# A change to a kernel

A Trainium2 kernel in raw Bass. Each change is traced through the code before it is run; then its result is given, and at the end why.

## The inputs

From the reference program:

~~~python
D_MODEL = 1024
BATCH = 1
SEQ = 512
DEPTH = 2
MIX_WIDTH = D_MODEL
SGU_CHUNK = 128
SGU_WIDTH = MIX_WIDTH // 2
SGU_GROUPS = 4
SGU_GROUP_DIM = SGU_WIDTH // SGU_GROUPS
ATT_WIDTH = MIX_WIDTH - SGU_WIDTH
ATT_HEAD_DIM = 64
ATT_HEADS = ATT_WIDTH // ATT_HEAD_DIM
IDX_HEADS = 4
IDX_HEAD_DIM = 64
TOPK_MAX = 256
ROPE_THETA = 500000.0
ROPE_FRACTION = 4
D_FF = 2816
Q_BLOCK = 128
RMS_EPS = 1e-6
N_MOD = 9
OFF_SGU_U = 0
OFF_SGU_V = OFF_SGU_U + SGU_WIDTH
OFF_Q = OFF_SGU_V + SGU_WIDTH
OFF_K = OFF_Q + ATT_WIDTH
OFF_V = OFF_K + ATT_WIDTH
OFF_IQ = OFF_V + ATT_WIDTH
OFF_IK = OFF_IQ + IDX_HEADS * IDX_HEAD_DIM
OFF_IW = OFF_IK + IDX_HEAD_DIM
PROJ_WIDTH = OFF_IW + IDX_HEADS
DEPTH_2 = 1
MEM_LEN = 256
HEAD_DIM = 64
LRU_WIDTH = D_MODEL // 2
LRU_BLOCKS = 8
LRU_BLOCK_W = LRU_WIDTH // LRU_BLOCKS
CONV_W = 4
LRU_C = 8.0
MOBA_HEADS = 4
MOBA_WIDTH = MOBA_HEADS * HEAD_DIM
MOBA_BLOCK = 256
MOBA_TOPK = 3
Q_CHUNK = 128
MEM_HEADS = 4
MEM_WIDTH = MEM_HEADS * HEAD_DIM
def setup_inputs(seed=0):
    out = dict(first_inputs(seed))
    for name, value in second_inputs(seed + 1).items():
        if name != "x":
            out[name + "_2"] = value
    return out
def setup_inputs(seed=0):
    import zlib
    import numpy as np
    out = dict(_drawn_inputs(seed))
    spreads = {}
    factors = {'ada_b': 2.798,
     'norm_ffn1': 8.0,
     'norm_mix': 5.538,
     'sgu_b': 8.0,
     'norm_ffn2': 8.0,
     'ffn1_norm_2': 6.474,
     'mix_norm_2': 4.797,
     'mem_norm_2': 8.0,
     'lru_conv_b_2': 10.167,
     'lru_a_b_2': 64.0,
     'lru_x_b_2': 45.988,
     'moba_q_norm_2': 27.766,
     'moba_k_norm_2': 24.904,
     'mem_q_norm_2': 8.0,
     'mem_k_norm_2': 8.0,
     'ffn2_norm_2': 21.596}
    for name, (base, spread) in spreads.items():
        noise = np.random.default_rng([zlib.crc32(name.encode()), seed]).standard_normal(out[name].shape)
        drawn = base * np.exp(spread * noise) if base else spread * noise
        out[name] = __import__('jax').numpy.asarray(drawn.astype(out[name].dtype))
    for name, factor in factors.items():
        out[name] = (out[name] * factor).astype(out[name].dtype)
    return out
~~~

## The kernel

This version passes the check below. Parts that the changes do not touch are left out, as marked.

~~~python
import numpy as np
import concourse.bass as bass
from concourse import mybir
from concourse.alu_op_type import AluOpType as ALU
F32 = mybir.dt.float32
F32R = mybir.dt.float32r
I32 = mybir.dt.int32
ACT = mybir.ActivationFunctionType
AX = mybir.AxisListType
P = 128
D = 1024
T = 512
TT = T // P
KD = D // P
DFF = 2816
LAYERS = 2
COLS = 256
FT = DFF // P
FT_A = 12
FT_B = FT - FT_A
UNIT = KD * COLS
UNIT_A = FT_A * COLS
UNIT_B = FT_B * COLS
# ... lines 24 to 26 left out
OUT_UNITS = D // COLS
FFN_UNITS = IN_UNITS + 2 * OUT_UNITS
N_MOD = 9
HD = 64
HEADS = 8
IDX_HEADS = 4
TOPK = T // 4
EPS = 1e-6
# ... lines 35 to 40 left out
L_FFN2 = L_MIX + MIX1_PROJ + OUT_UNITS
# ... lines 42 to 44 left out
S_FFN2 = S_MIX + MIX2_PROJ + OUT_UNITS
# ... lines 46 to 61 left out
def memory(nc):
# ... lines 63 to 72 left out
    m.wraw = at("wraw", 96 * K, [2, UNIT_A])
    m.wH = at("wH", 120 * K, [2, UNIT_A], F32R)
    m.wL = at("wL", 144 * K, [2, UNIT_A], F32R)
    m.mod_big = at("mod_big", 48 * K, [4, 4, D])
# ... lines 77 to 85 left out
    spare = UNIT * 4
    m.other = [at(f"other{j}", 96 * K + j * UNIT_A * 4 + spare, [2, T]) for j in range(2)]
    m.lowA = [at(f"lowA{j}", 120 * K + j * UNIT_A * 4 + spare, [2, T], F32R) for j in range(2)]
    m.lowB = [at(f"lowB{j}", 144 * K + j * UNIT_A * 4 + spare, [2, T], F32R) for j in range(2)]
# ... lines 90 to 92 left out
    m.memkL = at("memkL", 144 * K + UNIT_A * 4 + spare, [2, 256], F32R)
# ... lines 94 to 96 left out
    m.mem = at("mem", 72 * K, [KD, 256])
# ... lines 98 to 111 left out
    m.sq = at("sq", g + 8 * K, [2, T])
    m.acc = at("acc", g + 12 * K, [T])
# ... lines 114 to 126 left out
    m.mod_w = at("mod_w", a, [MOD_SLOTS, D])
    m.c = at("c", a + 8 * K, [D])
# ... lines 129 to 155 left out
    m.warm = small("warm", [P], F32R)
# ... lines 157 to 173 left out
    m.one = m.ones[:, 0:1]
    m.bank = [nc.alloc_psum_tensor(f"bank{i}", [P, 512], F32) for i in range(8)]
# ... lines 176 to 178 left out
def sp_units(sp, m, s, src, u0, n, size):
    with sp.Fori(0, n // 2) as i:
        for j in range(2):
            sp.wait_ge(s.low, u0 + 2 * i + j + 1)
            sp.dma_start(m.wraw[:, j, 0:size], src(2 * i + j)).then_inc(s.full[j], 16)
def sp_unit(sp, m, s, src, u, size):
    sp.wait_ge(s.low, u + 1)
    sp.dma_start(m.wraw[:, u % 2, 0:size], src).then_inc(s.full[u % 2], 16)
def pool_low(pool, nc, m, s, u0, n, size):
    with pool.Fori(0, n // 2) as i:
        for j in range(2):
            pool.wait_ge(s.high, u0 + 2 * i + j + 1)
            nc.gpsimd.tensor_tensor(m.wL[:, j, 0:size], m.wraw[:, j, 0:size], f(m.wH[:, j, 0:size]), ALU.subtract)\
                .then_inc(s.low, 1)
def pool_unit(pool, nc, m, s, j):
    return nc.gpsimd.tensor_tensor(m.wL[:, j, 0:UNIT], m.wraw[:, j, 0:UNIT], f(m.wH[:, j, 0:UNIT]), ALU.subtract)
def act_high(act, nc, m, s, u, j, pair, size):
    act.wait_ge(s.full[j], 16 * (pair + 1))
    act.wait_ge(s.mm, 2 * u + 2)
    nc.scalar.activation(m.wH[:, j, 0:size], m.wraw[:, j, 0:size], ACT.Copy).then_inc(s.high, 1)
def act_next(act, nc, m, s, u, size):
    if size:
        act_high(act, nc, m, s, u + 2, u % 2, (u + 2) // 2, size)
def keep_warm(nc, m, bank, n):
    for _ in range(n):
        nc.tensor.matmul(m.bank[bank][:], m.warm[:], m.warm[:].unsqueeze(1).to_broadcast([P, TT, P]), start=True, stop=True)
# ... lines 205 to 207 left out
    return nc.tensor.matmul(out, a[1], b[0], start=False, stop=last)
def pe_tiles(pe, nc, m, s, u, slot, banks, right, rows, waits=None, by_row=False):
    pe.wait_ge(s.low, u + 3)
    order = [(k, j) for k in range(rows) for j in range(2)] if by_row else [(k, j) for j in range(2) for k in range(rows)]
    for n, (k, j) in enumerate(order):
        if waits and j == 0:
            waits(k)
        at = k * COLS + j * P
        w = m.wH[:, slot, at:at + P], m.wL[:, slot, at:at + P]
        mm = pe_3(nc, banks[j], w, right(k), k == 0, k == rows - 1)
        if k == rows - 1:
            mm.then_inc(s.mm, 1)
def pe_rows(pe, nc, m, s, u, left, outs):
    pe.wait_ge(s.low, u + 3)
    for tt, out in enumerate(outs):
        for k in range(KD):
            hi, lo = left(k)
            w = [x[:, u % 2, k * COLS:(k + 1) * COLS] for x in (m.wH, m.wL)]
            mm = pe_3(nc, out, (hi[:, tt * P:(tt + 1) * P], lo[:, tt * P:(tt + 1) * P]), w, k == 0, k == KD - 1)
# ... lines 227 to 264 stand in the diff
        act.wait_ge(s.var, self.n + 1)
        nc.scalar.activation(m.nr[:, 0:tt], m.nv[:, 0:tt], ACT.Sqrt).then_inc(s.rt, 1)
    def pe_spread(self, pe, nc, m, s):
        pe.wait_ge(s.dg, self.n + 1)
        for tt in range(self.tokens // P):
# ... lines 270 to 276 stand in the diff
        if 8 * self.a + k >= 4:
            dve.wait_ge(s.hl, 8 * self.a + k - 3)
        w = self.tokens
        nc.vector.scalar_tensor_tensor(out=m.t[:, k % 4, 0:w], in0=self.src(m)[:, k], scalar=scale(k), in1=m.bank[7][:, 0:w],
                                       op0=ALU.mult, op1=ALU.mult).then_inc(s.tt, 1)
    def dve_low(self, dve, nc, m, s, k, hL, hH, shift):
        dve.wait_ge(s.hh, 8 * self.a + k + 1)
        t = m.t[:, k % 4, 0:self.tokens]
        if shift:
            nc.vector.scalar_tensor_tensor(out=hL, in0=t, scalar=shift(k), in1=f(hH), op0=ALU.add, op1=ALU.subtract)\
                .then_inc(s.hl, 1)
        else:
            nc.vector.tensor_tensor(hL, t, f(hH), ALU.subtract).then_inc(s.hl, 1)
    def dve_apply(self, dve, nc, m, s, hH, hL, scale, shift=None):
        self.dve_scale(dve, nc, m, s, 0, scale)
        self.dve_scale(dve, nc, m, s, 1, scale)
        for k in range(KD):
            self.dve_low(dve, nc, m, s, k, hL(k), hH(k), shift)
            if k + 2 < KD:
                self.dve_scale(dve, nc, m, s, k + 2, scale)
    def act_apply(self, act, nc, m, s, hH, shift=None):
        for k in range(KD):
# ... lines 299 to 305 stand in the diff
    dve.drain()
    nc.vector.scalar_tensor_tensor(out=t, in0=r, scalar=-0.5, in1=r, op0=ALU.mult, op1=ALU.mult)
    dve.drain()
    nc.vector.tensor_tensor(t, t, v, ALU.mult)
    dve.drain()
    return nc.vector.scalar_tensor_tensor(out=r, in0=t, scalar=1.5, in1=r, op0=ALU.add, op1=ALU.mult)
class Ffn:
    def __init__(self, n, u0, y0, norm, after, ahead):
        self.n, self.u0, self.y0, self.norm, self.after, self.ahead = n, u0, y0, norm, after, ahead
        self.ua, self.ub = u0 + IN_A, u0 + IN_A + OUT_UNITS
        self.uc = self.ub + IN_B
        self.f0 = FT * n
    def pe_group(self, pe, nc, m, s, u, f, waits=None):
        h = lambda k: (m.hH[:, k], m.hL[:, k])
        pe.wait_ge(s.silu, f + 2)
        pe_tiles(pe, nc, m, s, u, 0, [m.bank[0][:], m.bank[1][:]], h, KD, waits, by_row=waits is not None)
        pe.wait_ge(s.ufree, f + 2)
        pe_tiles(pe, nc, m, s, u + 1, 1, [m.bank[2][:], m.bank[3][:]], h, KD)
    def pe_out(self, pe, nc, m, s, u, rows, g0, y):
# ... lines 325 to 328 left out
        with pe.Fori(0, OUT_UNITS // 2) as i:
# ... lines 330 to 332 left out
    def pe(self, pe, nc, m, s):
# ... lines 334 to 336 left out
        with pe.Fori(1, IN_A // 2) as i:
            self.pe_group(pe, nc, m, s, self.u0 + 2 * i, self.f0 + 2 * i)
        self.pe_out(pe, nc, m, s, self.ua, FT_A, self.f0, self.y0)
        with pe.Fori(0, IN_B // 2) as i:
            self.pe_group(pe, nc, m, s, self.ub + 2 * i, self.f0 + FT_A + 2 * i)
        self.pe_out(pe, nc, m, s, self.uc, FT_B, self.f0 + FT_A, self.y0 + KD)
    def act_group(self, act, nc, m, s, u, pair, f, size):
        for j in range(2):
            act.wait_ge(s.mm, 4 + 2 * u + j + 1)
            act.wait_ge(s.ufree, f + j + 1)
            nc.scalar.activation(m.sg[:, j], m.bank[j][:], ACT.Silu).then_inc(s.silu, 1)
        act_high(act, nc, m, s, u + 2, 0, pair + 1, size)
        act_high(act, nc, m, s, u + 3, 1, pair + 1, size)
    def act(self, act, nc, m, s):
        for u, n, f, after in ((self.u0, IN_A, self.f0, UNIT_A), (self.ub, IN_B, self.f0 + FT_A, UNIT_B)):
            with act.Fori(0, n // 2 - 1) as i:
                self.act_group(act, nc, m, s, u + 2 * i, u // 2 + i, f + 2 * i, UNIT)
            last = n - 2
            self.act_group(act, nc, m, s, u + last, (u + last) // 2, f + last, after)
# ... lines 356 to 365 stand in the diff
            dve.wait_ge(s.silu, 2 + f0 + j + 1)
            dve.wait_ge(s.mm, 4 + 2 * u + 2 + j + 1)
            nc.vector.tensor_tensor(m.gut[:, j], m.sg[:, j], m.bank[2 + j][:], ALU.mult).then_inc(s.ufree, 1)
            dve.drain()
            nc.vector.tensor_copy(m.guH[:, tile + j], m.gut[:, j])
            dve.drain()
            nc.vector.tensor_tensor(m.guL[:, tile + j], m.gut[:, j], f(m.guH[:, tile + j]), ALU.subtract).then_inc(s.gu, 1)
    def dve(self, dve, nc, m, s, gate, mod=None, half_gate=None):
        if not mod:
            with dve.Fori(0, IN_A // 2) as i:
                self.dve_group(dve, nc, m, s, self.u0 + 2 * i, self.f0 + 2 * i, 2 * i)
        else:
            with dve.Fori(0, IN_A // 4) as i:
                for g in range(2):
                    mod.dve_half(dve, nc, m, s, mod.in_a, i, g)
                    self.dve_group(dve, nc, m, s, self.u0 + 4 * i + 2 * g, self.f0 + 4 * i + 2 * g, 4 * i + 2 * g)
                mod.dve_take(dve, nc, m, mod.in_a + i)
        if half_gate is not None:
            dve_half_gate(dve, nc, m, half_gate)
        dve_update(dve, nc, m, s, self.ua, gate)
        if mod and mod.in_b is not None:
# ... lines 387 to 399 left out
        dve_update(dve, nc, m, s, self.uc, gate, self.after)
    def sp(self, sp, m, s, w_in, w_a, w_b, mod=None):
        def two(u, src, at):
            for j in range(2):
                sp.wait_ge(s.low, u + at + j + 1)
                sp.dma_start(m.wraw[:, j, 0:UNIT], src(at + j)).then_inc(s.full[j], 16)
        def chunks(u, src, n, first, then):
            two(u, src, 0)
            with sp.Fori(0, n - 1) as i:
                two(u, src, 4 * i + 2)
                mod.sp_half(sp, m, s, first, i, 0)
                two(u, src, 4 * i + 4)
                mod.sp_half(sp, m, s, first, i, 1)
            two(u, src, 4 * n - 2)
# ... lines 414 to 416 left out
        if mod:
            chunks(self.u0, w_in, IN_A // 4, mod.in_a, lambda: sp_units(sp, m, s, w_a, self.ua, 2, UNIT_A))
            sp_units(sp, m, s, lambda i: w_a(2 + i), self.ua + 2, OUT_UNITS - 2, UNIT_A)
        else:
            sp_units(sp, m, s, w_in, self.u0, IN_A, UNIT)
            sp_units(sp, m, s, w_a, self.ua, OUT_UNITS, UNIT_A)
        if mod and mod.in_b is not None:
            last = lambda: sp_units(sp, m, s, lambda i: w_in(IN_UNITS - 2 + i), self.uc - 2, 2, UNIT)
            chunks(self.ub, lambda i: w_in(IN_A + i), IN_B // 4, mod.in_b, last)
            sp_units(sp, m, s, w_b, self.uc, 2, UNIT_B)
            mod.sp_half(sp, m, s, mod.in_b, IN_B // 4, 0)
            mod.sp_half(sp, m, s, mod.in_b, IN_B // 4, 1)
            sp_units(sp, m, s, lambda i: w_b(2 + i), self.uc + 2, OUT_UNITS - 2, UNIT_B)
        else:
            sp_units(sp, m, s, lambda i: w_in(IN_A + i), self.ub, IN_B, UNIT)
            sp_units(sp, m, s, w_b, self.uc, OUT_UNITS, UNIT_B)
def dve_half_gate(dve, nc, m, chunk):
    dve.drain()
    nc.vector.tensor_scalar(m.gate[:], m.mod[:, chunk * KD:(chunk + 1) * KD], 0.5, None, ALU.mult)
    dve.drain()
def dve_update(dve, nc, m, s, u, gate, after=None):
    dve.drain()
    for d in range(KD):
# ... lines 440 to 447 stand in the diff
        self.w, self.in_a, self.in_b = w, in_a, in_b
    def sp_half(self, sp, m, s, first, i, g):
        for k in range(4):
            n = KD * first + 4 * g + k
            sp.wait_ge(s.mod_used, KD * i + n + 1)
            sp.dma_start(m.mod_w[:, k % 2], self.w[first + i, 4 * g + k]).then_inc(s.mod_full[k % 2], 16)
    def dve_half(self, dve, nc, m, s, first, i, g):
        dve.drain()
        for k in range(4):
            dve.wait_ge(s.mod_full[k % 2], 16 * (4 * (first + i) + 2 * g + k // 2 + 1))
            mod_sum(nc, m, m.mod_w[:, k % 2], 4 * g + k).then_inc(s.mod_used, 1)
    def dve_take(self, dve, nc, m, c):
        at = c * KD
        dve.drain()
        nc.vector.tensor_tensor(m.mod[:, bass.ds(at + 2 * KD, KD)], m.red[:], m.mod_b[:, bass.ds(at, KD)], ALU.add)
        dve.drain()
def mod_sum(nc, m, w, k):
    return nc.vector.tensor_tensor_reduce(out=w, in0=w, in1=m.c[:], scale=1.0, scalar=0.0, op0=ALU.mult, op1=ALU.add,
                                          accum_out=m.red[:, k:k + 1])
WARM = (2, 1, 1, 0)
class Attention:
    N = TT * HEADS
    def __init__(self, head, value, parts):
        self.head, self.value, self.parts = head, value, parts
# ... lines 472 to 475 left out
    def of(self, n):
        q, k, mask, tiles = self.head(n % HEADS, n // HEADS)
        return q, k, mask, tiles * P, tiles
    def pe(self, pe, nc, m, s):
        def scores(n):
# ... lines 481 to 485 left out
            keep_warm(nc, m, 2 + n % 3, WARM[n // HEADS])
            pe_3(nc, m.bank[2 + n % 3][:, 0:w], q, k, True, True).then_inc(s.sc, 1)
        def turn(n):
            _, _, _, w, tiles = self.of(n)
# ... lines 490 to 492 left out
            for b in range(tiles):
                mm = nc.tensor.transpose(m.bank[5 + n % 3][:, b * P:(b + 1) * P], m.p[:, n % 3, b * P:(b + 1) * P], m.ident)
            mm.then_inc(s.tr, 1)
        def product(n):
            i, h = n // HEADS, n % HEADS
            _, _, _, w, tiles = self.of(n)
# ... lines 499 to 501 left out
            for b in range(tiles):
                mm = nc.tensor.matmul(m.bank[i % 2][:, h * HD:(h + 1) * HD], m.pT[:, n % 3, b * P:(b + 1) * P],
                                      self.value(h, b), start=(b == 0), stop=(b == tiles - 1))
            mm.then_inc(s.av, 1)
        def out(n):
            if n % HEADS == HEADS - 1:
                i = n // HEADS
                pe.wait_ge(s.on, i + 1)
                for d in range(4):
                    mm = nc.tensor.transpose(m.bank[i % 2][:, d * P:(d + 1) * P], m.bn[:, i % 2, d * P:(d + 1) * P], m.ident)
                mm.then_inc(s.bt, 1)
        for n in range(self.N + 4):
            self.steps(n, (0, scores), (1, turn), (2, product), (4, out))
    def dve(self, dve, nc, m, s, premask=None):
        def mask(n):
# ... lines 517 to 522 left out
            nc.vector.tensor_tensor_reduce(out=m.sm[:, n % 3, 0:w], in0=m.bank[2 + n % 3][:, 0:w], in1=mask,
                                           scale=-(HD ** -0.5), scalar=BIG, op0=ALU.add, op1=ALU.min,
# ... lines 525 to 576 left out
class Projections:
    def __init__(self, m, u0, ev0, a):
        self.m, self.u0, self.ev0, self.a = m, u0, ev0, a
# ... lines 580 to 587 left out
    def pe_tiles(self, pe, nc, s, n, waits=None):
        pe_tiles(pe, nc, self.m, s, self.u0 + n, n % 2, self.banks(pe, s, n), self.h, KD, waits,
                 by_row=waits is not None)
    def pe_rows(self, pe, nc, s, n):
        banks = self.banks(pe, s, n)
        outs = [banks[tt // 2][:, (tt % 2) * COLS:(tt % 2 + 1) * COLS] for tt in range(TT)]
        pe_rows(pe, nc, self.m, s, self.u0 + n, self.h, outs)
    def take(self, act, nc, s, n, outs, func=ACT.Copy):
        act_next(act, nc, self.m, s, self.u0 + n, UNIT)
        for j, (out, bank) in enumerate(outs):
            act.wait_ge(s.mm, 4 + 2 * (self.u0 + n) + j + 1)
# ... lines 599 to 605 left out
class Mix1:
    def __init__(self, m, u0, y0, norm, after):
        self.m, self.u0, self.y0, self.norm, self.after = m, u0, y0, norm, after
        self.index = [(i, h) for i in range(1, TT) for h in range(IDX_HEADS)]
        def head(h, i):
            m = self.m
            return ((pair(m.qH, h, i * P, P), low_pair(m.lowA, h, i * P, P)),
                    (pair(m.kH, h, 0, (i + 1) * P), low_pair(m.lowB, h, 0, (i + 1) * P)),
                    m.masks[:, ALIBI_AT[i]:ALIBI_AT[i] + (i + 1) * P], i + 1)
        self.attention = Attention(head, lambda h, b: self.m.v[:, b, h * HD:(h + 1) * HD],
                                   lambda h: 4 + h // 2 + 1)
    def pe(self, pe, nc, m, s):
        u0 = self.u0
        proj = Projections(m, u0, 0, self.norm.a)
        h, tiles, rows = proj.h, (lambda n: proj.pe_tiles(pe, nc, s, n)), (lambda n: proj.pe_rows(pe, nc, s, n))
        proj.pe_tiles(pe, nc, s, 0, lambda k: proj.pe_first(pe, s, k))
        tiles(1)
        pe.wait_ge(s.ev, 2)
        for tt in range(TT):
            mm = nc.tensor.transpose(m.bank[7][:, tt * IDX_HEADS:(tt + 1) * IDX_HEADS], m.rl[0:IDX_HEADS, 0, tt * P:(tt + 1) * P],
                                     m.ident[0:IDX_HEADS, 0:IDX_HEADS])
        mm.then_inc(s.wt, 1)
# ... lines 628 to 638 left out
        tiles(4)
        tiles(5)
        pe.wait_ge(s.sgw, 1)
        pe.wait_ge(s.relu, len(self.index))
        for g in range(4):
            for c in range(TT):
                nc.tensor.matmul(m.bank[4 + g][:, c * P:(c + 1) * P], m.ones[0:1, :], m.sgub[0:1, g], start=True, stop=False)
                mm = nc.tensor.matmul(m.bank[4 + g][:, c * P:(c + 1) * P], m.va[:, c, g * P:(g + 1) * P], m.sguT[:, g],
                                      start=False, stop=True)
            mm.then_inc(s.sgu, 1)
        for n in range(6, 10):
            tiles(n)
# ... lines 651 to 655 left out
        pe_mixed_out(pe, nc, m, s, u0 + MIX1_PROJ, self.y0)
# ... lines 657 to 665 left out
    def act(self, act, nc, m, s):
# ... lines 667 to 692 left out
        act_mixed_out(act, nc, m, s, u0 + MIX1_PROJ, self.after)
    def dve(self, dve, nc, m, s, gate):
        def rotate(x, other, out):
# ... lines 696 to 699 left out
            return nc.vector.tensor_tensor(out, m.ra[:], m.rb[:], ALU.add)
# ... lines 701 to 707 left out
        for n, (i, hh) in enumerate(self.index):
# ... lines 709 to 713 left out
            else:
                nc.vector.scalar_tensor_tensor(out=score[i], in0=m.rl[:, n % 2, 0:(i + 1) * P], scalar=w, in1=score[i],
                                               op0=ALU.mult, op1=ALU.add).then_inc(s.lacc, 1)
# ... lines 717 to 741 left out
        dve_update(dve, nc, m, s, self.u0 + MIX1_PROJ, gate, self.after)
class Mix2:
    SUMS = (6, 7, 0, 1, 2, 3, 4, 5)
    CHAIN = 8
    def __init__(self, m, u0, y0, norm, after):
        self.m, self.u0, self.y0, self.norm, self.after = m, u0, y0, norm, after
        def head(h, i):
            m = self.m
            if h < 4:
                return ((pair(m.qH, h, i * P, P), low_pair(m.lowA, h, i * P, P)),
                        (pair(m.qH, h + 4, 0, (i + 1) * P), low_pair(m.lowA, h + 4, 0, (i + 1) * P)),
                        m.mdh[:, h % 2, 0:(i + 1) * P], i + 1)
            return ((pair(m.cqH, h - 4, i * P, P), pair(m.lowB[0], h - 4, i * P, P)),
                    (pair(m.memkH, h - 4, 0, 256), pair(m.memkL, h - 4, 0, 256)), m.none[:], 2)
        def value(h, b):
            return self.m.mv[:, b, h * HD:(h + 1) * HD] if h < 4 else self.m.memv[:, b, (h - 4) * HD:(h - 3) * HD]
        self.attention = Attention(head, value, lambda h: 3 + h // 2 if h < 4 else 7 + (h - 4) // 2)
# ... lines 759 to 764 left out
    def act_spread(self, act, nc, m, s, r):
        _, tiles, at = self.chain(r)
# ... lines 767 to 770 left out
        nc.scalar.activation(m.rx[:, r % 2, 0:tiles * P].rearrange("p (t e) -> p t e", e=HD),
                             m.hr[:, at:at + 2 * tiles].unsqueeze(2).to_broadcast([P, 2 * tiles, HD]), ACT.Copy)\
# ... lines 773 to 786 left out
    def pe(self, pe, nc, m, s):
        proj = Projections(m, self.u0, 4, self.norm.a)
        proj.pe_tiles(pe, nc, s, 0, lambda k: proj.pe_first(pe, s, k))
        def head_sums(at):
            for n in (at, at + 1):
                _, tiles, col = self.chain(self.SUMS[n])
                pe.wait_ge(s.hsq, n + 1)
                for tt in range(tiles):
                    mm = nc.tensor.matmul(m.bank[4][:, col + 2 * tt:col + 2 * tt + 2], m.hs[:, n % 2, tt * P:(tt + 1) * P],
                                          m.sel, start=True, stop=True)
                mm.then_inc(s.hss, 1)
        def spread(r):
# ... lines 799 to 801 left out
            for tt in range(self.chain(r)[1]):
                mm = nc.tensor.transpose(m.bank[5 + r % 3][:, tt * P:(tt + 1) * P], m.rx[:, r % 2, tt * P:(tt + 1) * P],
                                         m.ident)
            mm.then_inc(s.hx, 1)
# ... lines 806 to 831 left out
        pe_mixed_out(pe, nc, m, s, self.u0 + MIX2_PROJ, self.y0)
    def act(self, act, nc, m, s):
        proj = Projections(m, self.u0, 4, self.norm.a)
        ig = self.input_gate
        def squares(at):
            for n in (at, at + 1):
                x, tiles, _ = self.chain(self.SUMS[n])
                if n >= 2:
                    act.wait_ge(s.hss, n - 1)
                nc.scalar.activation(m.hs[:, n % 2, 0:tiles * P], x, ACT.Square).then_inc(s.hsq, 1)
# ... lines 842 to 887 left out
        act_mixed_out(act, nc, m, s, self.u0 + MIX2_PROJ, self.after)
    def input_gate(self, c):
        return self.m.ig3[:, c] if c < 3 else self.m.ig1[:, 0]
    def dve(self, dve, nc, m, s):
        vec = lambda at: m.vec[:, at:at + 1]
        for c in range(4):
            dve.wait_ge(s.ev, 4 + c + 1)
            nc.vector.tensor_scalar(m.xb[:, c], m.lx[:, c], vec(V_CONVW + 12 + c), vec(V_CONVB + c), ALU.mult, ALU.add)
            for back in range(1, 4):
                dve.drain()
                mm = nc.vector.scalar_tensor_tensor(out=m.xb[:, c, back:], in0=m.lx[:, c, 0:T - back],
                                                    scalar=vec(V_CONVW + 4 * (3 - back) + c), in1=m.xb[:, c, back:],
                                                    op0=ALU.mult, op1=ALU.add)
            mm.then_inc(s.xb, 1)
        for c in range(4):
# ... lines 903 to 906 left out
            nc.vector.scalar_tensor_tensor(out=m.rg[:, c], in0=m.la[:], scalar=1.0, in1=m.rg[:, c], op0=ALU.add,
                                           op1=ALU.mult).then_inc(s.m2, 1)
            if c == 0:
                dve.wait_ge(s.hss, self.CHAIN)
                nc.vector.tensor_scalar(m.hv[:], m.bank[4][:, 0:56], 1.0 / HD, EPS, ALU.mult, ALU.add).then_inc(s.hvar, 1)
        newton(dve, nc, s.hrt, 1, m.hv[:], m.hr[:], m.ht[:]).then_inc(s.hn, 1)
        def normalize(r):
            x, tiles, _ = self.chain(r)
# ... lines 915 to 917 left out
            nc.vector.scalar_tensor_tensor(out=self.normalized(r), in0=x, scalar=vec(V_GAINS + r // 2),
                                           in1=m.bank[5 + r % 3][:, 0:tiles * P], op0=ALU.mult, op1=ALU.mult)\
                .then_inc(s.hq, 1)
        def recur(c):
# ... lines 922 to 928 left out
            nc.vector.tensor_tensor_scan(m.lb[:], m.lx[:, c], m.la[:], 0.0, ALU.mult, ALU.add)
# ... lines 930 to 948 left out
        dve_update(dve, nc, m, s, self.u0 + MIX2_PROJ, lambda d: 1.0, self.after)
    def pool_masks(self, pool, nc, m, s, tiles):
        for i in tiles:
# ... lines 952 to 960 left out
def dve_decay_rates(dve, nc, m, s):
    lam, (size, e, z, z2, minus, rate) = m.vec[:, V_LAM:V_LAM + 4], [m.sp[:, j] for j in range(6)]
    nc.vector.scalar_tensor_tensor(out=size, in0=lam, scalar=-1.0, in1=lam, op0=ALU.mult, op1=ALU.max).then_inc(s.lam, 1)
    dve.wait_ge(s.elam, 1)
    nc.vector.tensor_scalar(z, e, 2.0, None, ALU.add)
# ... lines 966 to 972 left out
    for n in range(15, 0, -2):
# ... lines 974 to 976 left out
        nc.vector.tensor_scalar(rate, rate, 1.0 / n, None, ALU.add)
    nc.vector.tensor_scalar(size, lam, -1.0, 0.0, ALU.mult, ALU.max)
    dve.drain()
    nc.vector.scalar_tensor_tensor(out=rate, in0=rate, scalar=2.0, in1=z, op0=ALU.mult, op1=ALU.mult)
    dve.drain()
    nc.vector.tensor_tensor(rate, rate, size, ALU.add)
    dve.drain()
    nc.vector.tensor_scalar(minus, rate, -8.0, None, ALU.mult)
    nc.vector.tensor_scalar(rate, rate, 8.0, None, ALU.mult).then_inc(s.c8, 1)
def sp_swap(sp, others, x, tiles, sem):
    half = HD // 8
    for lo in (0, HD):
        for e in range(2):
            to, of = lo + half * e, lo + half * (1 - e)
            for j, other in enumerate(others):
                n = min(tiles - 2 * j, tiles // len(others) + tiles % 2)
                sp.dma_start(other[to:to + half, 0:n], x[of:of + half, 2 * j:2 * j + n]).then_inc(sem, 16)
def pe_mixed_out(pe, nc, m, s, u, y0):
    pe.wait_ge(s.cl, TT)
    cat = lambda k: (m.guH[:, k], m.guL[:, k])
# ... lines 997 to 1007 stand in the diff
    def new(name):
        s.all.append(nc.alloc_semaphore(f"{tag}_{name}"))
        return s.all[-1]
    s.full = [new("full0"), new("full1")]
    s.high = new("high")
    s.low = new("low")
    s.mm = new("mm")
    s.silu = new("silu")
    s.ufree = new("ufree")
    s.gu = new("gu")
    s.y = new("y")
    s.sq = new("sq")
    s.acc = new("acc")
    s.ss = new("ss")
    s.var = new("var")
    s.rt = new("rt")
    s.dg = new("dg")
    s.spread = new("spread")
    s.tt = new("tt")
# ... lines 1027 to 1058 left out
    else:
# ... lines 1060 to 1062 left out
        s.mem = new("mem")
# ... lines 1064 to 1071 left out
        s.mult = new("mult")
# ... lines 1073 to 1083 left out
def setup_block(nc, m, a):
# ... lines 1085 to 1089 left out
    s.sq = nc.alloc_semaphore("i_sq")
    s.acc = nc.alloc_semaphore("i_acc")
    first = Norm(None, 0, None)
# ... lines 1093 to 1096 left out
    with nc.Block() as block:
# ... lines 1098 to 1108 left out
        def _(dve):
# ... lines 1110 to 1113 left out
            nc.vector.tensor_copy(m.warm[:], m.ident)
# ... lines 1115 to 1118 left out
            nc.vector.tensor_scalar(m.turn[:], m.ang[:], float(1 / (2 * np.pi)), MAGIC, ALU.mult, ALU.add)
            dve.drain()
            nc.vector.tensor_scalar(m.turn[:], m.turn[:], -MAGIC, None, ALU.add)
            for part in TWO_PI_PARTS:
                dve.drain()
                nc.vector.scalar_tensor_tensor(out=m.ang[:], in0=m.turn[:], scalar=-part, in1=m.ang[:], op0=ALU.mult, op1=ALU.add)
# ... lines 1125 to 1129 left out
            for d in range(KD):
                first.dve_add(dve, nc, m, s, d)
            dve.wait_ge(s.sil, 1)
            dve.wait_ge(s.bias, 16)
            for c in range(2):
                dve.drain()
                for k in range(KD):
                    if k % 4 == 0:
                        dve.wait_ge(s.big[2 * c + k // 4], 16)
                    mod_sum(nc, m, m.mod_big[:, 2 * c + k // 4, k % 4], k)
                dve.drain()
                at = (N_MOD - 2 + c) * KD
                nc.vector.tensor_tensor(m.mod[:, at + 2 * KD:at + 3 * KD], m.red[:], m.mod_b[:, at:at + KD], ALU.add)
        @block.scalar
        def _(act):
            act.wait_ge(s.c, 16)
            nc.scalar.activation(m.c[:], m.c[:], ACT.Silu).then_inc(s.sil, 1)
            act.wait_ge(s.ms, 1)
            act.wait_ge(s.ang, 1)
            nc.scalar.activation(m.sin[:], m.ang[:], ACT.Sin)
            nc.scalar.activation(m.cos[:], m.turn[:], ACT.Sin, scale=-1.0, bias=m.halfpi[:])
            act.wait_ge(s.cx, 16)
# ... lines 1152 to 1158 stand in the diff
    ffn2 = Ffn(1, L_FFN2, 3 * KD, norms[2], norms[3], 0)
    mod1, mod2 = Modulation(a["ada_w"][l], 0, 3), Modulation(a["ada_w"][l], 6, None)
    hH, hL = (lambda k: m.hH[:, k]), (lambda k: m.hL[:, k])
    shift = lambda chunk: (lambda k: m.mod[:, chunk * KD + k:chunk * KD + k + 1])
    scale = lambda k: m.A[:, k:k + 1]
    gate = lambda d: m.gate[:, d:d + 1]
    def dve_scale_of(dve, n):
        dve.drain()
        at = (3 * n + 1) * KD
        nc.vector.scalar_tensor_tensor(out=m.A[:], in0=m.mod[:, at:at + KD], scalar=1.0, in1=m.gains[:, n * KD:(n + 1) * KD],
                                       op0=ALU.add, op1=ALU.mult)
        dve.drain()
    with nc.Block() as block:
        @block.sync
        def _(sp):
            w_in = lambda g: (lambda i: a["ffn_in"][(2 * l + g) * IN_UNITS + i])
            w_a = lambda g: (lambda i: a["ffn_out_a"][(2 * l + g) * OUT_UNITS + i])
            w_b = lambda g: (lambda i: a["ffn_out_b"][(2 * l + g) * OUT_UNITS + i])
            sp.dma_start(m.mod_b[:], a["ada_b"][l]).then_inc(s.par, 16)
            sp.dma_start(m.gains[:], a["gains"][l]).then_inc(s.par, 16)
            ffn1.sp(sp, m, s, w_in(0), w_a(0), w_b(0), mod1)
            sp_units(sp, m, s, lambda i: a["mix"][l, i], L_MIX, 2, UNIT)
# ... lines 1181 to 1184 left out
            unit = lambda n: sp_unit(sp, m, s, a["mix"][l, n], L_MIX + n, UNIT)
# ... lines 1186 to 1190 left out
            sp_units(sp, m, s, lambda i: a["mix"][l, 4 + i], L_MIX + 4, 6, UNIT)
# ... lines 1192 to 1200 left out
            sp_units(sp, m, s, lambda i: a["mix"][l, MIX1_PROJ + i], L_MIX + MIX1_PROJ, OUT_UNITS, UNIT)
            ffn2.sp(sp, m, s, w_in(1), w_a(1), w_b(1), mod2)
        @block.gpsimd
        def _(pool):
            pool.sem_inc(s.low, 2)
            runs = lambda x: ((x.u0, IN_A, UNIT), (x.ua, OUT_UNITS, UNIT_A), (x.ub, IN_B, UNIT), (x.uc, OUT_UNITS, UNIT_B))
            for run in runs(ffn1):
                pool_low(pool, nc, m, s, *run)
            pool.wait_ge(s.low, L_MIX + 2)
            nc.gpsimd.memset(m.other[0][:], 0.0)
            nc.gpsimd.memset(m.other[1][:], 0.0).then_inc(s.clear, 1)
            pool_low(pool, nc, m, s, L_MIX, 4, UNIT)
            pool.wait_ge(s.par, 80)
            nc.gpsimd.affine_select(out=m.sguT[:], in_=m.sguT[:], pattern=[[0, 4], [1, P]], compare_op=ALU.is_ge, fill=0.0,
                                    base=0, channel_multiplier=-1).then_inc(s.sgw, 1)
            pool_low(pool, nc, m, s, L_MIX + 4, MIX1_PROJ - 4, UNIT)
            mix.pool_parts(pool, nc, m, s)
            pool_low(pool, nc, m, s, L_MIX + MIX1_PROJ, OUT_UNITS, UNIT)
            for run in runs(ffn2):
                pool_low(pool, nc, m, s, *run)
        @block.scalar
        def _(act):
            act.sem_inc(s.silu, 2)
            norms[0].act_sqrt(act, nc, m, s)
            act_high(act, nc, m, s, 0, 0, 0, UNIT)
# ... lines 1226 to 1235 stand in the diff
            ffn2.act(act, nc, m, s)
        @block.vector
        def _(dve):
            dve.sem_inc(s.ufree, 2)
            dve.sem_inc(s.y, 4)
            dve.sem_inc(s.mod_used, MOD_SLOTS)
            nc.vector.tensor_copy(m.mod[:, 0:2 * KD], m.mod[:, N_MOD * KD:(N_MOD + 2) * KD])
            dve.wait_ge(s.par, 32)
            dve_scale_of(dve, 0)
            norms[0].dve_rsqrt(dve, nc, m, s)
            norms[0].dve_apply(dve, nc, m, s, hH, hL, scale, shift(0))
            ffn1.dve(dve, nc, m, s, gate, mod1, half_gate=2)
            dve_scale_of(dve, 1)
            norms[1].dve_rsqrt(dve, nc, m, s)
            norms[1].dve_apply(dve, nc, m, s, hH, hL, scale, shift(3))
            mix.dve(dve, nc, m, s, lambda d: m.mod[:, 5 * KD + d:5 * KD + d + 1])
            dve_scale_of(dve, 2)
            norms[2].dve_rsqrt(dve, nc, m, s)
            norms[2].dve_apply(dve, nc, m, s, hH, hL, scale, shift(6))
            dve.wait_ge(s.csil, 1)
            ffn2.dve(dve, nc, m, s, gate, mod2, half_gate=8)
        @block.tensor
        def _(pe):
            pe.sem_inc(s.mm, 4)
            norms[0].pe_sum(pe, nc, m, s)
            norms[0].pe_spread(pe, nc, m, s)
            ffn1.pe(pe, nc, m, s)
            norms[1].pe_sum(pe, nc, m, s)
            norms[1].pe_spread(pe, nc, m, s)
            mix.pe(pe, nc, m, s)
            norms[2].pe_sum(pe, nc, m, s)
            norms[2].pe_spread(pe, nc, m, s)
            ffn2.pe(pe, nc, m, s)
    with nc.Block() as block:
        @block.gpsimd
        def _(pool):
# ... lines 1272 to 1279 stand in the diff
    hH, hL = (lambda k: m.hH[:, k]), (lambda k: m.hL[:, k])
    halves = lambda t: t.rearrange("p a (b n) -> p (a b) n", b=2)
    memH, memL = halves(m.guH[:, 0:4]), halves(m.guL[:, 4:8])
    gain = lambda at: (lambda k: m.vec[:, at + k:at + k + 1])
    half = lambda d: 0.5
    with nc.Block() as block:
        @block.sync
        def _(sp):
            w_in = lambda g: (lambda i: a["ffn_in"][(2 * LAYERS + g) * IN_UNITS + i])
            w_a = lambda g: (lambda i: a["ffn_out_a"][(2 * LAYERS + g) * OUT_UNITS + i])
            w_b = lambda g: (lambda i: a["ffn_out_b"][(2 * LAYERS + g) * OUT_UNITS + i])
            sp.dma_start(m.vec[:], a["vec"]).then_inc(s.vec, 16)
            sp_unit(sp, m, s, a["mem_kv"][0], 0, UNIT)
            sp_unit(sp, m, s, a["mem_kv"][1], 1, UNIT)
            sp.dma_start(m.mem[:], a["mem"]).then_inc(s.mem, 16)
            sp.dma_start(m.masks[:], a["alibi"]).then_inc(s.dist, 16)
            ffn1.sp(sp, m, s, w_in(0), w_a(0), w_b(0))
            sp_units(sp, m, s, lambda i: a["mix_2"][i], S_MIX, 2, UNIT)
            sp.wait_ge(s.y, 4 + 3 * KD)
            sp.dma_start(m.gatew[:], a["gate_w"]).then_inc(s.gw, 16)
            sp_units(sp, m, s, lambda i: a["mix_2"][2 + i], S_MIX + 2, MIX2_PROJ + OUT_UNITS - 2, UNIT)
# ... lines 1301 to 1306 left out
        def _(pool):
            pool.sem_inc(s.low, 2)
            nc.gpsimd.memset(m.none[:], 0.0)
            runs = lambda x: ((x.u0, IN_A, UNIT), (x.ua, OUT_UNITS, UNIT_A), (x.ub, IN_B, UNIT), (x.uc, OUT_UNITS, UNIT_B))
            pool_low(pool, nc, m, s, 0, MEM_UNITS, UNIT)
            for run in runs(ffn1):
                pool_low(pool, nc, m, s, *run)
            pool_low(pool, nc, m, s, S_MIX, MIX2_PROJ, UNIT)
# ... lines 1315 to 1321 left out
            pool_low(pool, nc, m, s, S_MIX + MIX2_PROJ + 2, OUT_UNITS - 2, UNIT)
# ... lines 1323 to 1325 left out
        def _(act):
            act.sem_inc(s.silu, 2)
            act.wait_ge(s.vec, 16)
            norms[0].act_sqrt(act, nc, m, s)
            act.wait_ge(s.mem, 16)
            for d in range(KD):
                norms[1].act_square(act, nc, m, s, d)
            act_high(act, nc, m, s, 0, 0, 0, UNIT)
            act_high(act, nc, m, s, 1, 1, 0, UNIT)
            norms[1].act_sqrt(act, nc, m, s)
            norms[1].act_apply(act, nc, m, s, lambda k: memH[:, k])
            for d in range(KD):
                norms[2].act_square(act, nc, m, s, d)
            for n, t in enumerate((m.memk, m.memv)):
                act_next(act, nc, m, s, n, UNIT)
                for j in range(2):
                    act.wait_ge(s.mm, 4 + 2 * n + j + 1)
                    nc.scalar.activation(t[:, j], m.bank[2 * n + j][:, 0:256], ACT.Copy).then_inc(s.ev, 1)
            norms[2].act_sqrt(act, nc, m, s)
            norms[2].act_apply(act, nc, m, s, hH)
# ... lines 1346 to 1355 stand in the diff
        def _(dve):
            dve.sem_inc(s.ufree, 2)
            dve.sem_inc(s.y, 4)
            norms[0].dve_rsqrt(dve, nc, m, s)
            dve.wait_ge(s.vec, 16)
            dve.wait_ge(s.spread, 1)
            for d in range(KD):
                nc.vector.scalar_tensor_tensor(out=m.x[:, d], in0=m.x[:, d], scalar=m.vec[:, V_FINAL + d:V_FINAL + d + 1],
                                               in1=m.bank[7][:], op0=ALU.mult, op1=ALU.mult).then_inc(s.y, 1)
            for d in range(KD):
                norms[1].dve_add(dve, nc, m, s, d)
            norms[1].dve_rsqrt(dve, nc, m, s)
            norms[1].dve_apply(dve, nc, m, s, lambda k: memH[:, k], lambda k: memL[:, k], gain(V_MEM))
            for n in (2, 3, 4):
                if n == 2:
                    for d in range(KD):
                        norms[n].dve_add(dve, nc, m, s, d)
                norms[n].dve_rsqrt(dve, nc, m, s)
                norms[n].dve_apply(dve, nc, m, s, hH, hL, gain({2: V_FFN1, 3: V_MIX, 4: V_FFN2}[n]))
# ... lines 1375 to 1382 left out
        def _(pe):
            pe.sem_inc(s.mm, 4)
# ... lines 1385 to 1387 left out
            mem = lambda k: (memH[:, k], memL[:, k])
            pe_tiles(pe, nc, m, s, 0, 0, [m.bank[0][:, 0:256], m.bank[1][:, 0:256]], mem, KD,
                     lambda k: pe.wait_ge(s.hl, k + 1), by_row=True)
            pe_rows(pe, nc, m, s, 1, mem, [m.bank[2][:, 0:256], m.bank[3][:, 0:256]])
# ... lines 1392 to 1424 left out
def ffn_units(w_in, w_out):
    pairs = [units(w_in[:, :DFF]), units(w_in[:, DFF:])]
    both = np.stack(pairs, axis=1).reshape(IN_UNITS, P, UNIT)
    return both, units(w_out[:FT_A * P]), units(w_out[FT_A * P:])
def mix1_units(w_in, w_out):
    sgu = D // 2
# ... lines 1431 to 1433 left out
    first = np.concatenate([ik, ik, iw, np.zeros((D, COLS - 132), w_in.dtype)], axis=1)
# ... lines 1435 to 1465 left out
def lay_out(v):
# ... lines 1467 to 1475 left out
    return {
        "x": tiles_of(v["x"][0].T),
        "c": v["c"].reshape(1, D),
        "positions": v["positions"].reshape(1, T),
        "constants": cst, "causal": causal, "alibi": alibi,
        "ada_w": in_order_of_use(v["ada_w"].transpose(0, 2, 1).reshape(LAYERS, N_MOD, KD, P, D)),
# ... lines 1482 to 1490 left out
        "mem": tiles_of(v["mem_2"][0].T),
# ... lines 1492 to 1496 left out
def kernel(**inputs):
# ... lines 1498 to 1509 left out
    return np.ascontiguousarray(got.transpose(1, 0, 2).reshape(D, T).T).reshape(1, T, D)
~~~

## The check

Each version is built for the chip and then run in the instruction-level simulator with its race detector on. The run must end, and the outputs must be finite and agree with the reference within bounds. A version can fail by a data race, a semaphore race, a deadlock, NaN or inf, wrong values, a read of memory that it has not written, or a refusal by the build. The simulator fills memory that was never written with NaN and refuses most reads of bytes that still belong to an earlier tile.

## Change 1, to the kernel above

~~~diff
--- before.py
+++ after.py
@@ -227,38 +227,49 @@
         if tt % (len(outs) // 2) == len(outs) // 2 - 1:
             mm.then_inc(s.mm, 1)
 class Norm:
-    def __init__(self, n, q, a, y0=None, tokens=T, src=None, warm=(0, 8, 9), warm_bank=2):
-        self.warm, self.warm_bank = warm, warm_bank
+    ADDS = 6
+    def __init__(self, n, q, a, y0=None, tokens=T, src=None, warm=(0, 6, 4)):
+        self.warm = warm
         self.n, self.q, self.a, self.y0, self.tokens, self.src = n, q, a, y0, tokens, src or (lambda m: m.x)
     def act_square(self, act, nc, m, s, d):
         if self.y0 is not None:
             act.wait_ge(s.y, 4 + self.y0 + d + 1)
         if d >= 3:
-            act.wait_ge(s.acc, 7 * self.q + d - 2)
+            act.wait_ge(s.acc, self.ADDS * self.q + d - 2)
         x = self.src(m)[:, d]
         out = m.acc[:, 0:self.tokens] if d == 0 else m.sq[:, d % 2, 0:self.tokens]
         nc.scalar.activation(out, x, ACT.Square).then_inc(s.sq, 1)
     def dve_add(self, dve, nc, m, s, d):
-        if d == 0:
+        if not 1 <= d <= self.ADDS:
             return
         dve.wait_ge(s.sq, 8 * self.q + d + 1)
         dve.drain()
         w = self.tokens
         nc.vector.tensor_tensor(m.acc[:, 0:w], m.acc[:, 0:w], m.sq[:, d % 2, 0:w], ALU.add).then_inc(s.acc, 1)
     def pe_sum(self, pe, nc, m, s):
-        keep_warm(nc, m, self.warm_bank, self.warm[0])
+        tiles = self.tokens // P
+        keep_warm(nc, m, 2, self.warm[0])
         if self.q is not None:
-            pe.wait_ge(s.acc, 7 * self.q + 7)
-        for tt in range(self.tokens // P):
+            pe.wait_ge(s.acc, self.ADDS * (self.q + 1))
+        for tt in range(tiles):
             mm = nc.tensor.matmul(m.bank[6][:, tt:tt + 1], m.acc[:, tt * P:(tt + 1) * P], m.one, start=True, stop=True)
         mm.then_inc(s.ss, 1)
-        keep_warm(nc, m, self.warm_bank, self.warm[1])
+        if self.q is not None:
+            pe.wait_ge(s.sq, 8 * self.q + 8)
+        for tt in range(tiles):
+            mm = nc.tensor.matmul(m.bank[5][:, tt:tt + 1], m.sq[:, 1, tt * P:(tt + 1) * P], m.one, start=True, stop=True)
+        mm.then_inc(s.ss, 1)
+        keep_warm(nc, m, 2, self.warm[1])
     def dve_rsqrt(self, dve, nc, m, s):
         tt = self.tokens // P
         v, r, t = m.nv[:, 0:tt], m.nr[:, 0:tt], m.nt[:, 0:tt]
-        dve.wait_ge(s.ss, self.n + 1)
+        dve.wait_ge(s.ss, 2 * self.n + 1)
         dve.drain()
-        nc.vector.tensor_scalar(v, m.bank[6][:, 0:tt], 1.0 / D, EPS, ALU.mult, ALU.add).then_inc(s.var, 1)
+        nc.vector.tensor_scalar(t, m.bank[6][:, 0:tt], 1.0 / D, EPS, ALU.mult, ALU.add)
+        dve.drain()
+        dve.wait_ge(s.ss, 2 * self.n + 2)
+        nc.vector.scalar_tensor_tensor(out=v, in0=m.bank[5][:, 0:tt], scalar=1.0 / D, in1=t, op0=ALU.mult, op1=ALU.add)\
+            .then_inc(s.var, 1)
         newton(dve, nc, s.rt, self.n + 1, v, r, t).then_inc(s.dg, 1)
     def act_sqrt(self, act, nc, m, s):
         tt = self.tokens // P
@@ -270,7 +281,7 @@
             mm = nc.tensor.matmul(m.bank[7][:, tt * P:(tt + 1) * P], m.nr[:, tt:tt + 1].to_broadcast([P, P]), m.ident,
                                   start=True, stop=True)
         mm.then_inc(s.spread, 1)
-        keep_warm(nc, m, self.warm_bank, self.warm[2])
+        keep_warm(nc, m, 2, self.warm[2])
     def dve_scale(self, dve, nc, m, s, k, scale):
         if k == 0:
             dve.wait_ge(s.spread, self.n + 1)
@@ -299,7 +310,6 @@
             act.wait_ge(s.tt, 8 * self.a + k + 1)
             t = m.t[:, k % 4, 0:self.tokens]
             nc.scalar.activation(hH(k), t, ACT.Identity, bias=shift(k) if shift else m.zero[:]).then_inc(s.hh, 1)
-BETWEEN = (22, 9, 12)
 def newton(dve, nc, roots, count, v, r, t):
     dve.wait_ge(roots, count)
     nc.vector.reciprocal(r, r)
@@ -356,10 +366,10 @@
             out = u + n
             for q in range(OUT_UNITS):
                 size = after if q < OUT_UNITS - 2 else (UNIT if after == UNIT_A else self.ahead)
-                act_next(act, nc, m, s, out + q, size)
-                if after == UNIT_B and self.after:
-                    self.after.act_square(act, nc, m, s, 2 * q)
-                    self.after.act_square(act, nc, m, s, 2 * q + 1)
+                if after == UNIT_A or not self.after:
+                    act_next(act, nc, m, s, out + q, size)
+                else:
+                    act_squares(act, nc, m, s, self.after, q, out + q, size)
     def dve_group(self, dve, nc, m, s, u, f0, tile):
         for j in range(2):
             dve.drain()
@@ -440,8 +450,7 @@
         dve.wait_ge(s.mm, 4 + 2 * u + d + 1)
         nc.vector.scalar_tensor_tensor(out=m.x[:, d], in0=m.bank[4 + d % 4][:], scalar=gate(d), in1=m.x[:, d],
                                        op0=ALU.mult, op1=ALU.add).then_inc(s.y, 1)
-        if after and d % 2:
-            after.dve_add(dve, nc, m, s, d - 1)
+        if after:
             after.dve_add(dve, nc, m, s, d)
 class Modulation:
     def __init__(self, w, in_a, in_b):
@@ -997,11 +1006,15 @@
     for q in range(OUT_UNITS):
         pe.wait_ge(s.y, y0 + 2 * q + 2)
         pe_tiles(pe, nc, m, s, u + q, q % 2, [m.bank[4 + 2 * (q % 2)][:], m.bank[5 + 2 * (q % 2)][:]], cat, KD)
+def act_squares(act, nc, m, s, after, q, u, size):
+    after.act_square(act, nc, m, s, 2 * q)
+    after.act_square(act, nc, m, s, 2 * q + 1)
+    if q == OUT_UNITS - 1 and after.n is not None:
+        after.act_sqrt(act, nc, m, s)
+    act_next(act, nc, m, s, u, size)
 def act_mixed_out(act, nc, m, s, u, after):
     for q in range(OUT_UNITS):
-        act_next(act, nc, m, s, u + q, UNIT)
-        after.act_square(act, nc, m, s, 2 * q)
-        after.act_square(act, nc, m, s, 2 * q + 1)
+        act_squares(act, nc, m, s, after, q, u + q, UNIT)
 def signals(nc, tag, first):
     s = Signals()
     s.all = []
@@ -1152,7 +1165,7 @@
             for d in range(KD):
                 first.act_square(act, nc, m, s, d)
 def layer_block(nc, m, s, a, l):
-    norms = [Norm(0, None, 0), Norm(1, 0, 1, y0=KD, warm=BETWEEN), Norm(2, 1, 2, y0=2 * KD, warm=BETWEEN),
+    norms = [Norm(0, None, 0), Norm(1, 0, 1, y0=KD), Norm(2, 1, 2, y0=2 * KD),
              Norm(None, 2, None, y0=4 * KD)]
     ffn1 = Ffn(0, L_FFN1, 0, norms[0], norms[1], UNIT)
     mix = Mix1(m, L_MIX, 2 * KD, norms[1], norms[2])
@@ -1226,10 +1239,8 @@
             act_high(act, nc, m, s, 1, 1, 0, UNIT)
             norms[0].act_apply(act, nc, m, s, hH, shift(0))
             ffn1.act(act, nc, m, s)
-            norms[1].act_sqrt(act, nc, m, s)
             norms[1].act_apply(act, nc, m, s, hH, shift(3))
             mix.act(act, nc, m, s)
-            norms[2].act_sqrt(act, nc, m, s)
             norms[2].act_apply(act, nc, m, s, hH, shift(6))
             act.wait_ge(s.crow, 16)
             nc.scalar.activation(m.c[:], m.c[:], ACT.Silu).then_inc(s.csil, 1)
@@ -1272,8 +1283,8 @@
             for x in s.all:
                 pool.sem_clear(x)
 def second_block(nc, m, s, a):
-    norms = [Norm(0, None, None), Norm(1, 0, 0, tokens=256, src=lambda m: m.mem), Norm(2, 1, 1, y0=0, warm_bank=5),
-             Norm(3, 2, 2, y0=2 * KD, warm=BETWEEN), Norm(4, 3, 3, y0=3 * KD, warm=BETWEEN)]
+    norms = [Norm(0, None, None), Norm(1, 0, 0, tokens=256, src=lambda m: m.mem), Norm(2, 1, 1, y0=0),
+             Norm(3, 2, 2, y0=2 * KD), Norm(4, 3, 3, y0=3 * KD)]
     ffn1 = Ffn(0, S_FFN1, KD, norms[2], norms[3], UNIT)
     mix = Mix2(m, S_MIX, 3 * KD, norms[3], norms[4])
     ffn2 = Ffn(1, S_FFN2, 4 * KD, norms[4], None, 0)
@@ -1346,10 +1357,8 @@
             act.wait_ge(s.lam, 1)
             nc.scalar.activation(m.sp[:, 1], m.sp[:, 0], ACT.Exp, scale=-1.0).then_inc(s.elam, 1)
             ffn1.act(act, nc, m, s)
-            norms[3].act_sqrt(act, nc, m, s)
             norms[3].act_apply(act, nc, m, s, hH)
             mix.act(act, nc, m, s)
-            norms[4].act_sqrt(act, nc, m, s)
             norms[4].act_apply(act, nc, m, s, hH)
             ffn2.act(act, nc, m, s)
         @block.vector
~~~

### Trace

1. The diff, in order.
- `Norm`: `ADDS = 6`, warm counts (0, 6, 4), and the `warm_bank` parameter dropped.
- `act_square`: the `s.acc` threshold now steps by 6 per norm.
- `dve_add`: runs for d = 1..6 only.
- `pe_sum`: waits `s.acc`, sums `m.acc` into bank 6, waits `s.sq`, sums `m.sq[:, 1]` into bank 5, and increments `s.ss` twice.
- `dve_rsqrt`: waits `s.ss` at 2n+1 and 2n+2, and combines bank 6 through `m.nt` with bank 5.
- `pe_spread`: warming goes to bank 2.
- `BETWEEN` is removed.
- `Ffn.act`, `act_squares` and `act_mixed_out`: squares come before `act_next`, and `act_sqrt` moves inside.
- `dve_update`: one `dve_add` per d.
- Norm lists: `warm=BETWEEN` and `warm_bank=5` are gone.
- Four outer `act_sqrt` calls are removed.

2. Are the sq slots safe with the seventh square left in slot 1? d = 0 goes to `acc`, d = 1 to slot 1, d = 2 to slot 0. d = 3 waits `acc >= 6q+1`, so add 1 has finished with slot 1. d = 4 waits 6q+2, so add 2 is done with slot 0. d = 7 waits 6q+5, so add 5 is done with slot 1. Add 6 reads slot 0. Slot 1 then keeps square 7 for the tensor engine, which waits `s.sq >= 8q+8`. The counts close: 6 increments of `acc` and 8 of `sq` per norm.

3. Can the next norm overwrite `acc` or slot 1 while the tensor engine still reads them? In the second block, norms[1] is followed at once by the squares of norms[2]. Before them the scalar queue has `norms[1].act_sqrt`, which waits `s.var`. That increment follows `dve.wait_ge(s.ss, 2 * self.n + 2)`, and the second `ss` increment comes after both groups of matmuls. Closed.

4. A norm with q None (n = 0 of each block) has no wait on `sq`. Its square 7 was written in the preceding block, just as square 0 and the sums in `acc` were handled. Whether another buffer overlays `m.sq` in between rests on left-out lines; nothing printed writes there.

5. Bank 5 as a sum target: is `dve_update` still reading it? It reads `m.bank[4 + d % 4]`, so bank 5 at d = 1 and 5, bank 6 at d = 2 and 6. The tensor engine waits `acc >= 6(q+1)`, the increment of add 6, issued after updates 5 and 6 and behind the `dve.drain()` in `dve_add`. Both banks are free. Update 7 reads bank 7, which is written only after `s.dg`. No overlap.

6. Operands of the new vector instruction: `in0=m.bank[5][:, 0:tt]` is PSUM, `in1=t` is SBUF, and the output is SBUF fp32. The Trainium skill's PSUM page allows at most one PSUM tensor input to a VectorE instruction. The write of `t` is separated from its read by a drain. EPS is added once, in the first instruction. `newton` begins to overwrite `t` only after the root wait and a further drain. Legal and numerically right.

7. Can squares ahead of `act_next` deadlock? For ffn1, q = 0: square 0 waits y for d = 0, which needs matmul unit uc, whose high part was made in the last `act_group`. Square 1 likewise. `act_next` then prepares uc+2, which the tensor engine needs only after uc+1, already prepared. At q = 1, squares 2 and 3 need unit uc+1, then uc+3 is prepared. At q = 2, squares 4 and 5 need uc+2, and L_MIX is prepared. At q = 3, squares 6 and 7 need uc+3. Then `act_sqrt` waits `s.var`: the tensor engine's `pe_sum` needs acc and sq only, and the vector engine needs ss. None needs L_MIX+1, which is prepared afterwards. Adds: add 1 waits sq 8q+2, which needs y for d = 0 and 1, both earlier on the vector queue. No cycle.

8. The `act_sqrt` calls removed are for norms[1], norms[2] (layers) and norms[3], norms[4] (second block). Each is replaced where that norm is the `after` argument, since n is not None. The layer's final norm has n None and issues none. ffn2 of the second block has `after` None and takes the `act_next` branch. One root per norm remains.

9. Warming bank in ordinary norms: bank 2 after an FFN was read by the vector engine for `gut`, before the `gu` products that the output matmuls use. After attention, its scores are consumed before the output projection. Those uses close.

10. norms[2] of the second block had `warm_bank=5` and now warms bank 2. Who owns bank 2 then? The tensor queue ran `pe_rows(pe, nc, m, s, 1, mem, [m.bank[2][:, 0:256], m.bank[3][:, 0:256]])`, leaving the memory values there. The scalar engine reads them by `nc.scalar.activation(t[:, j], m.bank[2 * n + j][:, 0:256], ACT.Copy)` with n = 1.

11. The scalar order is `norms[1].act_apply`, eight `norms[2].act_square`, an `act_next`, the copies of banks 0 and 1, an `act_next`, the copies of banks 2 and 3, then `norms[2].act_sqrt`. The tensor engine's `pe_sum` for norms[2] (q = 1) waits `acc >= 12` and `sq >= 16`. Sixteen is reached at the last square, before any of the four copies. Eight narrow matmuls into banks 6 and 5 follow, then `keep_warm(nc, m, 2, self.warm[1])` issues six 512-column matmuls with `start=True` into bank 2.

12. Does anything order them behind the copy of bank 2? The two waits in `pe_sum` name only acc and sq, and the `ss` increments are produced by the tensor engine itself. The copies increment `s.ev`, which `pe_sum` does not wait on. The root, and so `dg` before `pe_spread`, does come after the copies, but that protects only warm[2], not warm[1]. The tensor lines around this call (1392 onward) are left out; an `ev` wait could stand there, though none is printed. The first FFN group needs none for banks 0 to 3, since its operands come from `act_apply`, after the copies.

13. The effect: the warm matmuls replace the memory values with products of the identity, or write bank 2 while the scalar engine reads it. The skill's PSUM page states that a TensorE write with a ScalarE read on one bank and quadrant is a collision. Two copies and possibly a wait on a weight unit stand before the read, so the overlap is wide.

14. Weighing: slots, counts, deadlock and operand checks close. The remaining fault is the unordered write of bank 2 by norms[2]'s warming against the scalar copy of the memory values. Wrong memory values would follow on many schedules, but the race detector should speak first. The forecast is a data race, with the left-out tensor lines as the only reservation.

Verdict before the run: it fails with a data race (chance of passing: 12 in 100).

### Result

The version failed with a data race.

~~~text
PsumBankConflict: PSUM bank conflict (core 0): Activation READ(bank2) and the earlier PE WRITE(bank2) both use PSUM bank 2, partitions 0-31, and nothing orders them: the earlier instruction is PE instruction #9286 and engine Activation is only synchronized with PE instructions through #9274.
Prior Instruction I-8992 :  PE Matmult out=[dt.float32@bank2_set:[[512, 128], [1, 512]]] in=[dt.float32r@m_warm_126_set:[[128, 128], [0, 4], [1, 128]], dt.float32r@m_warm_126_set:[[128, 128], [1, 128]]] start_tensor_calc=True stop_tensor_calc=True tile_size=(128, 128) tile_position=(0, 0) 
Current Instruction I-7175 : ACT Activation wait:S[s_mm]>=7 out=[dt.float32@m_memv_110_set:[[512, 128], [1, 256]]] in=[dt.float32@bank2_set:[[512, 128], [1, 256]], 0, 1, 0] func=ActivationFunctionType.Copy  update:S[s_ev]++1
~~~

## Trying a fix

Steps 10 to 13 found it: I-7175 copies bank 2 into m_memv after s_mm>=7, and I-8992 is norms[2]'s warming. Warming needs a bank without a pending reader: banks 0 to 3 hold memory projections, 5 and 6 sums, 7 the spread; bank 4 remains.

~~~diff
--- before.py
+++ after.py
@@ -249,5 +249,5 @@
     def pe_sum(self, pe, nc, m, s):
         tiles = self.tokens // P
-        keep_warm(nc, m, 2, self.warm[0])
+        keep_warm(nc, m, 4, self.warm[0])
         if self.q is not None:
             pe.wait_ge(s.acc, self.ADDS * (self.q + 1))
@@ -260,5 +260,5 @@
             mm = nc.tensor.matmul(m.bank[5][:, tt:tt + 1], m.sq[:, 1, tt * P:(tt + 1) * P], m.one, start=True, stop=True)
         mm.then_inc(s.ss, 1)
-        keep_warm(nc, m, 2, self.warm[1])
+        keep_warm(nc, m, 4, self.warm[1])
     def dve_rsqrt(self, dve, nc, m, s):
         tt = self.tokens // P
@@ -282,5 +282,5 @@
                                   start=True, stop=True)
         mm.then_inc(s.spread, 1)
-        keep_warm(nc, m, 2, self.warm[2])
+        keep_warm(nc, m, 4, self.warm[2])
     def dve_scale(self, dve, nc, m, s, k, scale):
         if k == 0:
~~~

After an output projection, warming follows the wait for add 6, and updates 0 and 4, the readers of bank 4, precede that add on the vector queue. For norms[2] no printed line reads bank 4 then. Later matmuls refill it in tensor queue order. No count or allocation changes. What remains is a left-out reader of bank 4, or a later fault that the first race hid. Chance of passing: 88 in 100.

The patched version passed the check.

The run confirms that neither the conflict on bank 2 nor a later fault remains in the simulator; the patched version was not run on a chip. The patch cures the fault: norms[2]'s warming no longer shares a bank with the copies, and no wait is added. It moves every norm's warming to bank 4, where only norms[2] was shown to need it, and gives up no overlap. The forecast named left-out readers of bank 4 as its reservation.

## Why change 1 failed

The rule that decides the case is on the Trainium skill's PSUM page: TensorE must not write a bank and quadrant while ScalarE reads it. The page gives a hardware error and mostly wrong data for the overlap. A write landing before the copy would also replace the memory values. Before the change, `warm_bank=5` kept this norm's warming off bank 2. A chip would be harmed; the failing version was not run on one.

The trace in hindsight. The forecast was right. Steps 10 to 12 decided it: bank 2 still holds the memory values, the waits of `pe_sum` recount to 12 and 16, and the copies raise only `s.ev`. Warm counts (0, 6, 4) and the eight sum matmuls recount correctly. Step 12 reserved a possible `ev` wait in left-out lines; the message's "nothing orders them" settles that. Step 4 left the overlay of `m.sq` open on left-out lines; the patched version's pass shows no such fault in the simulator.

To carry over. When a per-call scratch PSUM bank is folded into one default, check for each call who still reads that bank, and whether the waits before the scratch matmuls cover that read rather than only the operands of the sum.
